# Per-layer-embedding tail: PSUM pairs reassigned to start gating earlier, and the last 64-row block handled by a split path of its own

A Trainium2 kernel in raw Bass, reviewed for correctness before it was run.

## The reference

~~~python
import jax, jax.numpy as jnp
from jax import lax
import numpy as np
D_MODEL = 1024
BATCH = 1
SEQ = 1024
DEPTH = 1
DEC_BATCH = 8
DEC_SEQ = 8
PAST_LEN = 256
PAGE_SIZE = 128
CONV_WIDTH = D_MODEL // 2
SB_HEADS = 8
SB_HEAD_DIM = 64
SB_WIDTH = SB_HEADS * SB_HEAD_DIM
KSIZE = 3
D_FF = 2816
PLE_DIM = 256
Q_BLOCK = 128
EPS = 1e-6
SB_BIAS_INIT = -6.0
IN_SIZES = [CONV_WIDTH] * 3 + [SB_WIDTH] * 3 + [D_MODEL] * 2
N_IN = sum(IN_SIZES)
IN_SPLITS = np.cumsum(IN_SIZES)[:-1].tolist()
kernel_name = "gated_shortconv_stickbreaking_convffn_decode_step"
def rms_norm(x, g):
    xf = x.astype(jnp.float32)
    y = xf * lax.rsqrt(jnp.mean(xf * xf, axis=-1, keepdims=True) + EPS)
    return (y * g.astype(jnp.float32)).astype(x.dtype)
def causal_dwconv(u, prev, w, b=None):
    t = u.shape[1]
    full = jnp.concatenate([prev.astype(u.dtype), u], axis=1)
    y = w[0] * full[:, 0:t]
    for j in range(1, KSIZE):
        y = y + w[j] * full[:, j:j + t]
    if b is not None:
        y = y + b
    return y, full[:, t:]
def sb_block(q, k, v, bias, q_pos, k_pos):
    z = jnp.einsum('bqhd,bkhd->bhqk', q.astype(jnp.float32), k.astype(jnp.float32)) * (SB_HEAD_DIM ** -0.5)
    z = z + bias.astype(jnp.float32)[None, :, None, None]
    mask = k_pos[None, :] < q_pos[:, None]
    log_beta = jax.nn.log_sigmoid(z)
    log_keep = jnp.where(mask, jax.nn.log_sigmoid(-z), 0.0)
    later = lax.cumsum(log_keep, axis=3, reverse=True) - log_keep
    a = jnp.where(mask, jnp.exp(log_beta + later), 0.0)
    return jnp.einsum('bhqk,bkhd->bqhd', a, v.astype(jnp.float32))
def stick_breaking(q, k, v, bias):
    t = q.shape[1]
    off = k.shape[1] - t
    outs = []
    for s in range(0, t, Q_BLOCK):
        e = min(s + Q_BLOCK, t)
        kend = off + e
        q_pos = off + jnp.arange(s, e)
        k_pos = jnp.arange(kend)
        outs.append(sb_block(q[:, s:e], k[:, :kend], v[:, :kend], bias, q_pos, k_pos))
    return jnp.concatenate(outs, axis=1)
def trunk_layer(x, p, k_past, v_past, conv_prev, ffn_prev,
                g_pre_mix, w_in, w_conv_a, w_a, w_b, sb_bias, w_o, g_post_mix,
                g_pre_ffn, w_up, w_conv_f, b_conv_f, w_down, g_post_ffn,
                w_ple, g_ple_gate, w_ple_gate, g_post_ple):
    bsz, t, _ = x.shape
    h = rms_norm(x, g_pre_mix)
    cb, cc, ch, q, k, v, ga, gb = jnp.split(h @ w_in, IN_SPLITS, axis=-1)
    conv_u, conv_state = causal_dwconv(cc * ch, conv_prev, w_conv_a)
    y_a = (cb * conv_u) @ w_a
    q = q.reshape(bsz, t, SB_HEADS, SB_HEAD_DIM)
    k = k.reshape(bsz, t, SB_HEADS, SB_HEAD_DIM)
    v = v.reshape(bsz, t, SB_HEADS, SB_HEAD_DIM)
    k_all = jnp.concatenate([k_past.astype(k.dtype), k], axis=1)
    v_all = jnp.concatenate([v_past.astype(v.dtype), v], axis=1)
    o = stick_breaking(q, k_all, v_all, sb_bias).astype(x.dtype).reshape(bsz, t, SB_WIDTH)
    y_b = o @ w_b
    merged = jax.nn.sigmoid(ga) * y_a + jax.nn.sigmoid(gb) * y_b
    x = x + rms_norm(merged @ w_o, g_post_mix)
    up, ffn_state = causal_dwconv(rms_norm(x, g_pre_ffn) @ w_up, ffn_prev, w_conv_f, b_conv_f)
    gate, val = jnp.split(up, 2, axis=-1)
    x = x + rms_norm((jax.nn.gelu(gate) * val) @ w_down, g_post_ffn)
    e = (p @ w_ple) * jax.nn.sigmoid(rms_norm(x, g_ple_gate) @ w_ple_gate)
    x = x + rms_norm(e, g_post_ple)
    return x, k, v, conv_state, ffn_state
def setup_inputs(seed: int = 0) -> dict:
    key = jax.random.key(seed)
    ks = iter(jax.random.split(key, 40))
    f32 = jnp.float32
    n_pages = PAST_LEN // PAGE_SIZE
    n_used = DEC_BATCH * n_pages
    n_pool = n_used + n_used // 4
    def nrm(shape, scale=1.0):
        return jax.random.normal(next(ks), shape, f32) * scale
    def gain(shape):
        return 1.0 + 0.05 * jax.random.normal(next(ks), shape, f32)
    x_prompt = nrm((BATCH, SEQ, D_MODEL))
    x_sample = nrm((DEC_BATCH, DEC_SEQ, D_MODEL))
    cache_k = nrm((DEPTH, n_pool, PAGE_SIZE, SB_HEADS, SB_HEAD_DIM))
    cache_v = nrm((DEPTH, n_pool, PAGE_SIZE, SB_HEADS, SB_HEAD_DIM))
    state_conv = nrm((DEPTH, DEC_BATCH, KSIZE - 1, CONV_WIDTH))
    state_ffn_conv = nrm((DEPTH, DEC_BATCH, KSIZE - 1, 2 * D_FF))
    page_table = jax.random.permutation(next(ks), n_pool)[:n_used].reshape(DEC_BATCH, n_pages).astype(jnp.int32)
    p_prompt = nrm((DEPTH, BATCH, SEQ, PLE_DIM))
    p_sample = nrm((DEPTH, DEC_BATCH, DEC_SEQ, PLE_DIM))
    return {
        "x_prompt": x_prompt, "x_sample": x_sample,
        "cache_k": cache_k, "cache_v": cache_v,
        "state_conv": state_conv, "state_ffn_conv": state_ffn_conv,
        "page_table": page_table, "p_prompt": p_prompt, "p_sample": p_sample,
        "g_pre_mix": gain((DEPTH, D_MODEL)),
        "w_in": nrm((DEPTH, D_MODEL, N_IN), D_MODEL ** -0.5),
        "w_conv_a": nrm((DEPTH, KSIZE, CONV_WIDTH), KSIZE ** -0.5),
        "w_a": nrm((DEPTH, CONV_WIDTH, D_MODEL), CONV_WIDTH ** -0.5),
        "w_b": nrm((DEPTH, SB_WIDTH, D_MODEL), SB_WIDTH ** -0.5),
        "sb_bias": SB_BIAS_INIT + nrm((DEPTH, SB_HEADS), 0.1),
        "w_o": nrm((DEPTH, D_MODEL, D_MODEL), D_MODEL ** -0.5),
        "g_post_mix": gain((DEPTH, D_MODEL)),
        "g_pre_ffn": gain((DEPTH, D_MODEL)),
        "w_up": nrm((DEPTH, D_MODEL, 2 * D_FF), D_MODEL ** -0.5),
        "w_conv_f": nrm((DEPTH, KSIZE, 2 * D_FF), KSIZE ** -0.5),
        "b_conv_f": nrm((DEPTH, 2 * D_FF), 0.01),
        "w_down": nrm((DEPTH, D_FF, D_MODEL), D_FF ** -0.5),
        "g_post_ffn": gain((DEPTH, D_MODEL)),
        "w_ple": nrm((DEPTH, PLE_DIM, D_MODEL), PLE_DIM ** -0.5),
        "g_ple_gate": gain((DEPTH, D_MODEL)),
        "w_ple_gate": nrm((DEPTH, D_MODEL, D_MODEL), D_MODEL ** -0.5),
        "g_post_ple": gain((DEPTH, D_MODEL)),
    }
def reference(x_prompt, x_sample, cache_k, cache_v, state_conv, state_ffn_conv, page_table,
              p_prompt, p_sample, g_pre_mix, w_in, w_conv_a, w_a, w_b, sb_bias, w_o, g_post_mix,
              g_pre_ffn, w_up, w_conv_f, b_conv_f, w_down, g_post_ffn,
              w_ple, g_ple_gate, w_ple_gate, g_post_ple):
    n_pages = PAST_LEN // PAGE_SIZE
    nb_p = x_prompt.shape[0]
    nb_s = x_sample.shape[0]
    xp, xs = x_prompt, x_sample
    kp_l, vp_l, cp_l, fp_l = [], [], [], []
    ks_l, vs_l, cs_l, fs_l = [], [], [], []
    for i in range(DEPTH):
        lw = (g_pre_mix[i], w_in[i], w_conv_a[i], w_a[i], w_b[i], sb_bias[i], w_o[i], g_post_mix[i],
              g_pre_ffn[i], w_up[i], w_conv_f[i], b_conv_f[i], w_down[i], g_post_ffn[i],
              w_ple[i], g_ple_gate[i], w_ple_gate[i], g_post_ple[i])
        empty_kv = jnp.zeros((nb_p, 0, SB_HEADS, SB_HEAD_DIM), xp.dtype)
        xp, kp, vp, cp, fp = trunk_layer(
            xp, p_prompt[i], empty_kv, empty_kv,
            jnp.zeros((nb_p, KSIZE - 1, CONV_WIDTH), xp.dtype),
            jnp.zeros((nb_p, KSIZE - 1, 2 * D_FF), xp.dtype), *lw)
        k_past = cache_k[i][page_table].reshape(nb_s, n_pages * PAGE_SIZE, SB_HEADS, SB_HEAD_DIM)
        v_past = cache_v[i][page_table].reshape(nb_s, n_pages * PAGE_SIZE, SB_HEADS, SB_HEAD_DIM)
        xs, ksm, vsm, csm, fsm = trunk_layer(
            xs, p_sample[i], k_past, v_past, state_conv[i], state_ffn_conv[i], *lw)
        kp_l.append(kp); vp_l.append(vp); cp_l.append(cp); fp_l.append(fp)
        ks_l.append(ksm); vs_l.append(vsm); cs_l.append(csm); fs_l.append(fsm)
    return (xp, xs,
            jnp.stack(kp_l), jnp.stack(vp_l), jnp.stack(cp_l), jnp.stack(fp_l),
            jnp.stack(ks_l), jnp.stack(vs_l), jnp.stack(cs_l), jnp.stack(fs_l))
_drawn_inputs = setup_inputs
def setup_inputs(seed=0):
    import zlib
    import numpy as np
    out = dict(_drawn_inputs(seed))
    spreads = {}
    factors = {'sb_bias': 8.0, 'b_conv_f': 7.739, 'g_ple_gate': 5.719}
    for name, (base, spread) in spreads.items():
        noise = np.random.default_rng([zlib.crc32(name.encode()), seed]).standard_normal(out[name].shape)
        drawn = base * np.exp(spread * noise) if base else spread * noise
        out[name] = __import__('jax').numpy.asarray(drawn.astype(out[name].dtype))
    for name, factor in factors.items():
        out[name] = (out[name] * factor).astype(out[name].dtype)
    return out
~~~

## The kernel before

This version passed the check below.

Parts that the change does not touch are left out, as marked.

~~~python
from contextlib import ExitStack, contextmanager
import concourse.bass as bass
from concourse import mybir
F32 = mybir.dt.float32
F32R = mybir.dt.float32r
I32 = mybir.dt.int32
ALU = mybir.AluOpType
ACT = mybir.ActivationFunctionType
ds = bass.ds
P = 128
D = 1024
KD = D // P
SEQ = 1024
NB, NT = 8, 8
NS = NB * NT
TOK = SEQ + NS
GROUPS = [(0, 384), (384, 384), (768, 320)]
NG = 3
BLK = SEQ // P
CW = 512
NC4 = CW // P
FF = 2816
NFF = FF // P
PLE = 256
PAGES = 2
EPS = 1e-6
SCALE = 64 ** -0.5
BIG = 1.0e30
UW = SEQ + 2 + NB * (NT + 2)
US = SEQ + 2
STEPS = [None] + [(qh, c, i, h) for qh in range(2) for c in range(qh, -1, -1) for i in range(4) for h in range(2)]
NSTEP = len(STEPS)
SAMPLE = 0
STATE_SLOT = 12
SAMPLE_SLOT = 13
SLOTS = NSTEP + 3
IN_FILL = 21
PIECES = IN_FILL * KD // SLOTS
assert PIECES * SLOTS == IN_FILL * KD
AHEAD = 1
FILL_AT = {(KD * i + KD - 1) // PIECES: i for i in range(IN_FILL)}
M_ITER = 13
PM_ITER = 12
# ... lines 44 to 48 left out
MASKED = [s for s in range(NSTEP) if step_shape(s)[1] is not None]
VALUES = [list(range(s, s + 4)) for s in range(1, NSTEP, 4)]
VALUES_AT = {g[-1] + 3: i for i, g in enumerate(VALUES)}
OUT_AT = {VALUES[i][-1] + 3: i for i in (1, 5)}
NVAL = 2 * len(VALUES)
# ... lines 54 to 61 left out
ENDS = job_ends()
J_OUT = NC4 * 10 + 8
J_UP = J_OUT + KD
J_LAST = J_UP + 64
LAST_UP = J_LAST - 3
WIDE0, WIDE1 = ENDS[J_OUT], ENDS[-1]
LAST0 = ENDS[J_LAST - 1]
NBK = BLK + 1
N_OUT, N_X, N_Y, N_Z, N_E = (NBK * i for i in range(5))
# ... lines 71 to 91 left out
def build(nc, inp, out, gate_spill, x1_spill, x2_spill):
    with ExitStack() as ctx:
        def sem(name):
            return ctx.enter_context(nc.semaphore(name))
        BASE = 16512
        TOP = 229368
# ... lines 98 to 114 left out
        ACTS = 8 * TOK * 4
        R1, R2, R3 = 0, 2 * ACTS, 4 * ACTS
        RTOP = TOP - BASE
# ... lines 118 to 206 left out
        ug, uv = a.take("ug", [P, UW]), a.take("uv", [P, UW])
        cg, cv = a.take("cg", [P, TOK]), a.take("cv", [P, TOK])
        fw = a.take("fw", [P, 2, 2, 20])
        fso = a.take("fso", [P, 2, 2, 18])
        fsot = a.take("fsot", [72, P])
        x2l = at("x2l", [P, KD, TOK], R3T, F32R)
        junk2 = at("junk2", [P, 512], R3T + ACTS).bitcast(mybir.dt.bfloat16)
        ch0 = at("ch0", [P, TOK], 163840, F32R)
        cl0 = at("cl0", [P, TOK], 169984, F32R)
        def first_branch(t, k):
            return (ch0 if t is ch else cl0)[:, :] if k == 0 and t in (ch, cl) else t[:, k, :]
        def f(t):
            return t.bitcast(F32)
        pairs = [nc.alloc_psum_tensor(f"pair{i}", [P, 1024], F32) for i in range(4)]
        banks = [pairs[i // 2][:, i % 2 * 512:i % 2 * 512 + 512] for i in range(8)]
        turn = pairs[3]
        def out_pair(b):
            return pairs[2 - b % 3]
        PAIR1 = 3 * 10 * NC4
        def unit_bank(u):
            if u < PAIR1:
                return banks[u % 2]
            if u < WIDE0:
                return banks[(2, 3, 6, 7, 0, 1)[(u - PAIR1) % 6]]
            return banks[(4, 5, 2, 3, 0, 1)[(u - WIDE0) % 6]]
        sb_ = banks[3:5]
        pb_ = banks[5:7]
        mb_ = banks[6:8]
        ob_ = banks[7]
        xb_ = banks[2]
        x_in = [sem(f"x_in{b}") for b in range(NBK)]
        const_in = sem("const_in")
        page_in = sem("page_in")
        raw_in = [sem("raw_in0"), sem("raw_in1")]
        pk_in = [sem("pk_in0"), sem("pk_in1")]
        pv_in = sem("pv_in")
        cwr_in = sem("cwr_in")
# ... lines 244 to 259 left out
        g_acc0 = sem("g_acc0")
        g_lo = sem("g_lo")
        g_wl = sem("g_wl")
        a_hi = sem("a_hi")
        a_x0n, a_x0h = sem("a_x0n"), sem("a_x0h")
        a_m = sem("a_m")
        a_keep, a_beta, a_wT = (sem(n) for n in ("a_keep", "a_beta", "a_wT"))
        a_self = sem("a_self")
        a_qk = sem("a_qk")
        a_x = sem("a_x")
        a_xhi = sem("a_xhi")
        a_kv, a_u, a_gt = sem("a_kv"), sem("a_u"), sem("a_gt")
        a_gelu = sem("a_gelu")
        a_no, a_nx, a_ny, a_nz, a_ne = (sem(n) for n in ("a_no", "a_nx", "a_ny", "a_nz", "a_ne"))
        a_hx = sem("a_hx")
        a_ph = sem("a_ph")
        a_gate = sem("a_gate")
        a_gh = sem("a_gh")
        d_lo = sem("d_lo")
        d_unit = sem("d_unit")
        d_x0, d_x0l = sem("d_x0"), sem("d_x0l")
        d_u, d_c = sem("d_u"), sem("d_c")
        d_h = sem("d_h")
        d_self = sem("d_self")
        d_qbd = sem("d_qbd")
        d_qk = sem("d_qk")
        d_far, d_left, d_w = (sem(n) for n in ("d_far", "d_left", "d_w"))
        d_so = sem("d_so")
        d_t = sem("d_t")
        d_x = sem("d_x")
        d_xlo = sem("d_xlo")
        d_mrg = sem("d_mrg")
        d_cg = sem("d_cg")
        d_act = sem("d_act")
        d_eps = sem("d_eps")
        d_nrm, d_x1, d_bl = (sem(n) for n in ("d_nrm", "d_x1", "d_bl"))
        d_ny, d_x2, d_rz, d_xl = (sem(n) for n in ("d_ny", "d_x2", "d_rz", "d_xl"))
# ... lines 297 to 312 left out
        NPOOL = ck.shape[0]
# ... lines 314 to 335 left out
        IN_COLS = [(3 * CW, P), (4 * CW, P), (5 * CW, P), (CW, P), (2 * CW, P), (0, P),
                   (6 * CW, 2 * P), (6 * CW + P, 2 * P), (6 * CW + D, 2 * P), (6 * CW + D + P, 2 * P)]
        NIN = len(IN_COLS)
        NJOBS = NIN * NC4 + 8 + 8 + 4 + 60 + 2 + 2 + 2
        def block_rows(b):
            return P if b < BLK else NS
        def group_blocks(g):
            return range(3 * g, 3 * g + 3)
        def span(b):
            return slice(b * P, b * P + block_rows(b))
        def part(t, g):
# ... lines 347 to 362 left out
        def _(sp):
            def hold(sem_, value):
                sp.wait_ge(sem_, value)
                sp.sem_inc(sp_held, 1)
            job = Count()
            def load(parts, free=None):
# ... lines 369 to 373 left out
                for dst, src in parts(raw[s]):
                    sp.dma_start(dst, src).then_inc(raw_in[s], 16)
                job.step()
            def tall(w, col):
# ... lines 378 to 393 left out
            def broadcast(dst, gain, done):
                sp.dma_start(dst[:, :], inp[gain].rearrange("l d -> (l d)").partition_broadcast(P)).then_inc(done, 16)
            def x_start(b):
                dst = xn[:, b, :] if b < BLK else xlast[0:NS, :]
                sp.dma_start(dst, xp[:, b, :] if b < BLK else xsm).then_inc(x_in[b], 16)
            x_start(0)
            broadcast(g_mix, "g_pre_mix", g_mix_in)
# ... lines 401 to 406 left out
            for b in range(5, NBK):
                x_start(b)
            sp.dma_start(bias[:, :], inp["sb_bias"].rearrange("l h -> (l h)").partition_broadcast(P)).then_inc(const_in, 16)
            sp.dma_start(pgt[:, :], inp["page_table"].rearrange("b g -> (b g)").rearrange("(o n) -> o n", o=1)).then_inc(page_in, 16)
            hold(page_in, 16)
            miscn = Count()
            def rows_in(c):
                sp.dma_start(cwr[0:2 * NB, :], st_c[:, ds(c * P, P)]).then_inc(cwr_in, 16)
                sp.dma_start(cwr[2 * NB:2 * NB + 3, :], wc[:, ds(c * P, P)]).then_inc(cwr_in, 16)
            def cached(c, q, dst, src, done):
                for i in range(4):
                    e = 4 * q + i
                    page = sp.value_load(pgt[0:1, e:e + 1], min_val=0, max_val=NPOOL - 1)
                    sp.dma_start(dst(q, i), src[ds(page, 1), :, ds(c * P, P)].rearrange("o p d -> p (o d)")).then_inc(done, 16)
            def keys(c, q):
                cached(c, q, lambda q, i: pk[:, q % 2, i, :], ck, pk_in[q % 2])
# ... lines 423 to 431 left out
            gtn = Count()
            def pair(c, last):
                load(in_job(c, 2))
                hold(p_m, miscn.at(2))
# ... lines 436 to 480 left out
            def gates(m, s):
                for h in range(2):
                    sp.dma_start(gat[2 * s + h][:, :], gate_spill[ds(h * KD + m, 1), :, :].rearrange("o p t -> p (o t)")).then_inc(gat_in[s], 16)
            gates(0, 0)
            gates(1, 1)
# ... lines 486 to 491 left out
            for k in range(3):
                load(row(w_o, k))
            def natural(b, prompt, sample):
                return prompt[:, b, :] if b < BLK else sample
            def spilled(t, b):
                return t[b:b + 1, 0:block_rows(b), :].rearrange("o p d -> p (o d)")
            def x_block(b):
                sp.dma_start(xb[b % 2][0:block_rows(b), :], natural(b, xp, xsm)).then_inc(xb_in[b % 2], 16)
            def up_rows(pr, misc):
                if misc is not None:
                    hold(p_m, misc)
                for i in range(4):
                    r, col = 20 * i, ds((pr * 2 + i // 2) * P + i % 2 * FF, P)
                    sp.dma_start(fr[r:r + 16, :], st_f[:, col]).then_inc(cwr_in, 16)
                    sp.dma_start(fr[r + 16:r + 19, :], wf[:, col]).then_inc(cwr_in, 16)
                    sp.dma_start(fr[r + 19:r + 20, :], inp["b_conv_f"][:, col]).then_inc(cwr_in, 16)
            hold(p_unit, ENDS[J_OUT - 1])
            hold(d_mrg, 8 * NG)
# ... lines 510 to 522 left out
            for b in range(NBK):
                hold(d_x1, b + 1)
                sp.dma_start(spilled(x1_spill, b), x1[b % 2][0:block_rows(b), :]).then_inc(x1_out[b % 2], 16)
                if b + 2 < NBK:
                    x_block(b + 2)
# ... lines 528 to 531 left out
            hold(d_nrm, NBK)
            sp.dma_start(pn[:, 0:BLK, :], pp).then_inc(p_in, 16)
            sp.dma_start(pn[0:NS, BLK, :], psm).then_inc(p_in, 16)
            mf = Count()
            mf.base = NC4 * PM_ITER
# ... lines 537 to 553 left out
            load(wide(w_down, 18, 512))
            sp.dma_start(gains[:, :], inp["g_ple_gate"].rearrange("l (k p) -> p (l k)", p=P), allow_slow_non_contiguous=True).then_inc(gains_in, 16)
            load(wide(w_down, 20, 0))
            load(wide(w_down, 20, 512))
            hold(p_unit, ENDS[LAST_UP])
            for k in range(6):
                sp.dma_start(wraw[k][:, :], w_gate[:, k:k + 1, :].rearrange("p o n -> p (o n)")).then_inc(gate_in[k], 16)
            for i in range(2):
                hold(x1_out[i], 16 * ((NBK - i + 1) // 2))
            broadcast(g_ffn, "g_post_ffn", g_in[1])
            def x1_block(b):
                sp.dma_start(xr[b % 2][0:block_rows(b), :], spilled(x1_spill, b)).then_inc(xr_in[b % 2], 16)
            def x2_block(b):
                hold(d_x2, b + 1)
                sp.dma_start(spilled(x2_spill, b), x2[b % 2][0:block_rows(b), :]).then_inc(x2_out[b % 2], 16)
                if b + 2 < NBK:
                    x1_block(b + 2)
            def x2_again(b):
                hold(x2_out[b % 2], 16 * (b // 2 + 1))
                sp.dma_start(x3[0:block_rows(b), :], spilled(x2_spill, b)).then_inc(x3_in, 16)
            x1_block(0)
            x1_block(1)
            load(row(w_gate, 6))
            load(row(w_gate, 7))
            x2_block(0)
            x2_block(1)
            load(wide(w_ple, 0, 0), (g_wl, 7))
            load(wide(w_ple, 0, 512), (g_wl, 8))
            assert job.base == NJOBS, job.base
            hold(g_wl, 9)
            x2_again(0)
            for b in range(NBK):
                if b + 2 < NBK:
                    x2_block(b + 2)
                hold(d_out, b + 1)
                rows_ = block_rows(b)
                sp.dma_start(natural(b, yp_o, ys_o), e_[b % 2][0:rows_, :]).then_inc(y_out[b % 2], 16)
                if b + 1 < NBK:
                    x2_again(b + 1)
            hold(y_out[0], 16 * 5)
            hold(y_out[1], 16 * 4)
            hold(so_out, 16 * (NC4 * 2 + 22 * 4))
        @block.gpsimd
        def _(pool):
            me = Count()
            def then(ins):
                ins.then_inc(g_self, 1)
                pool.wait_ge(g_self, me.step())
            g = nc.gpsimd
            then(g.memset(ident[:, :], 0.0))
            g.affine_select(out=ident[:, :], in_=ident[:, :], compare_op=ALU.not_equal, fill=1.0, base=0,
                            pattern=[[-1, P]], channel_multiplier=1).then_inc(g_const, 1)
            then(g.memset(far[:, :], 0.0))
            g.affine_select(out=far[:, :], in_=far[:, :], compare_op=ALU.is_gt, fill=-BIG, base=0,
                            pattern=[[-1, P]], channel_multiplier=1).then_inc(g_const, 1)
            then(g.memset(farh[:, :, :, :], 1.0))
            then(g.affine_select(out=farh[:, :, :, :], in_=farh[:, :, :, :], compare_op=ALU.is_gt, fill=0.0, base=0,
                                 pattern=[[-NT, 2], [-2 * NT, NB], [-1, NT]], channel_multiplier=1))
            then(g.affine_select(out=farh[:, :, :, :], in_=farh[:, :, :, :], compare_op=ALU.is_gt, fill=0.0, base=NT,
                                 pattern=[[NT, 2], [2 * NT, NB], [0, NT]], channel_multiplier=-1))
            then(g.tensor_tensor(sfar[:, :].rearrange("p (b t) -> p b t", t=NT), farh[:, 0, :, :], farh[:, 1, :, :], ALU.add))
            g.tensor_scalar(sfar[:, :], sfar[:, :], -1.0, BIG, ALU.add, ALU.mult).then_inc(g_const, 1)
            then(g.memset(hrow[:, :], 1.0))
            then(g.affine_select(out=hrow[:, :], in_=hrow[:, :], compare_op=ALU.is_ge, fill=0.0, base=-NT,
# ... lines 618 to 622 left out
            g.tensor_copy(hsel[:, 1:2], hrow[:, 0:1])
            g.tensor_scalar(hsel[:, 0:1], hrow[:, 0:1], -1.0, 1.0, ALU.mult, ALU.add).then_inc(g_const, 1)
            g.memset(qpad[:, :], 0.0)
            g.memset(qbd[:, :, :, :], 0.0).then_inc(g_const, 1)
            pool.wait_ge(p_o, NBK)
            pool.wait_ge(d_nrm, NBK)
            g.memset(y[:, :, :], 0.0).then_inc(g_acc0, 1)
            def low(j, hi, lo):
                pool.wait_ge(a_hi, j + 1)
                g.tensor_tensor(lo[:, :], raw[j % 2][:, :], f(hi[:, :]), ALU.subtract).then_inc(g_wl, 1)
            pool.wait_ge(d_lo, J_LAST + 1)
            for k in range(6):
# ... lines 635 to 642 left out
        def _(act):
# ... lines 644 to 657 left out
            def whi():
                s = job.base % 2
                act.wait_ge(raw_in[s], rawn[s].step(32))
                if job.base >= 2:
                    act.wait_ge(p_unit, ends(job.base - 2))
                s_.activation(wh[s][:, :], raw[s][:, :], ACT.Copy).then_inc(a_hi, 1)
                job.step()
            pmn = Count()
            def evac(ops, done=None, b=None):
# ... lines 667 to 674 left out
                ins.then_inc(a_m, 1)
            def tables(name):
                s_.preload_act_table_set(name)
            tables("natural_log_exp_and_others")
# ... lines 679 to 684 left out
            def x0_root(b, n):
                r = xst[:, 16 + b:16 + b + n]
                then(s_.activation(r, xst[:, b:b + n], ACT.Ln, scale=1.0 / D, bias=xst[:, 40:41]))
                s_.activation(r, r, ACT.Exp, scale=-0.5).then_inc(a_x0n, 1)
            def x0_high(b):
                for j in range(2):
                    act.wait_ge(p_x0, 2 * b + j + 1)
                    src = x0_pair(b)[:, 512 * j:512 * j + 512].rearrange("p (k n) -> p k n", n=P)[:, :, 0:block_rows(b)]
                    s_.activation(xh[:, 4 * j:4 * j + 4, span(b)], src, ACT.Copy).then_inc(a_x0h, 1)
            act.wait_ge(d_eps, 1)
            x0_square(0)
# ... lines 696 to 716 left out
            vno, soo, att = Count(), Count(), Count()
            def pair(c, first, last=False):
                def unit_in(j, gr):
                    u = unit_of(j, gr, first)
# ... lines 721 to 918 left out
            def rows():
                evac(lambda b: [(fw[:, :, :, :], b[:, 0:80].rearrange("p (u h n) -> p u h n", u=2, h=2))])
            def summed_squares(src, junk, col, rows_, done):
                then(s_.activation(junk[0:rows_, :], src, ACT.Square, accum_out=st[0:rows_, col:col + 1]))
                r = st[0:rows_, 45 + col:46 + col]
                then(s_.activation(r, st[0:rows_, col:col + 1], ACT.Ln, scale=1.0 / D, bias=st[0:rows_, 100:101]))
                s_.activation(r, r, ACT.Exp, scale=-0.5).then_inc(done, 1)
            def high(b, dst, n):
                for j in range(2):
                    act.wait_ge(p_tx, 2 * n + j + 1)
                    src = turn[:, 512 * j:512 * j + 512].rearrange("p (k n) -> p k n", n=P)[:, :, 0:block_rows(b)]
                    s_.activation(dst[:, 4 * j:4 * j + 4, span(b)], src, ACT.Copy).then_inc(a_hx, 1)
            for k in range(1, KD):
                whi_to(wout[k][0], ENDS[J_OUT])
# ... lines 933 to 948 left out
            for i in range(2 * NG):
                act.wait_ge(p_p, i + 1)
                gr, k = i // 2, i % 2
                w = GROUPS[gr][1]
                s_.activation(part(ph[:, k, :], gr), turn[:, i % 2 * 512:i % 2 * 512 + w], ACT.Copy).then_inc(a_ph, 1)
            unit.base = WIDE0
            cgn, acn = Count(), Count()
# ... lines 956 to 1008 left out
            def gate_hi(k):
# ... lines 1010 to 1012 left out
                then(s_.activation(raw_, raw_, ACT.Copy, scale=gains[:, k:k + 1]))
                s_.activation(wgate[k][0][:, :], raw_, ACT.Copy).then_inc(a_gh, 1)
            def gate_last(k, turn_):
                s = k % 2
# ... lines 1017 to 1020 left out
                act.wait_ge(p_unit, ENDS[J_LAST + 1])
                s_.activation(wgate[k][0][:, :], raw[s][:, :], ACT.Copy).then_inc(a_hi, 1)
                job.step()
            gate_hi(0)
# ... lines 1025 to 1034 left out
            act.wait_ge(so_out, soo.at())
            def y_first(b):
                r = block_rows(b)
                act.wait_ge(p_ty, b + 1)
                summed_squares(turn[0:r, :], junk2, N_Y + b, r, a_ny)
            def y_second(b):
                r = block_rows(b)
                act.wait_ge(d_x2, b + 1)
                summed_squares(x2[b % 2][0:r, :], junk2, N_Z + b, r, a_nz)
            def sigmoid(b):
                r = block_rows(b)
                tables("sigmoid_and_others")
                act.wait_ge(p_g, b + 1)
                act.wait_ge(d_rz, b + 1)
                if b >= 2:
                    act.wait_ge(y_out[b % 2], 16 * (b // 2))
                else:
                    act.wait_ge(g_wl, 10)
                s_.activation(e_[b % 2][0:r, :], pairs[b % 2][0:r, :], ACT.Sigmoid, scale=st[0:r, 45 + N_Z + b:46 + N_Z + b]).then_inc(a_gate, 1)
                tables("natural_log_exp_and_others")
            def e_squares(b):
                r = block_rows(b)
                act.wait_ge(d_e, b + 1)
                summed_squares(e_[b % 2][0:r, :], junk2, N_E + b, r, a_ne)
            y_first(0)
            y_second(0)
            high(0, x2h, NBK)
            y_first(1)
            gate_last(6, 1)
            gate_last(7, 1)
            y_second(1)
            for b in range(NBK):
                if b + 1 < NBK:
                    high(b + 1, x2h, NBK + b + 1)
                if b == 0:
                    whi_to(wh[0], ENDS[J_LAST + 1])
                    whi_to(wh[1], ENDS[J_LAST + 1])
                    assert job.base == NJOBS, job.base
                if b + 2 < NBK:
                    y_first(b + 2)
                if b:
                    e_squares(b - 1)
                sigmoid(b)
                if b + 2 < NBK:
                    y_second(b + 2)
            e_squares(NBK - 1)
        @block.vector
        def _(dve):
            v = nc.vector
            me = Count()
            job, unit, xhn = Count(), Count(), Count()
            def then(ins):
                ins.then_inc(d_self, 1)
                dve.wait_ge(d_self, me.step())
            def wlo():
                s = job.base % 2
                dve.wait_ge(a_hi, job.step())
                v.tensor_tensor(wl[s][:, :], raw[s][:, :], f(wh[s][:, :]), ALU.subtract).then_inc(d_lo, 1)
            def bank(gr):
                u = unit.base
                dve.wait_ge(p_unit, unit.step())
                return unit_bank(u)[:, 0:GROUPS[gr][1]]
            then(v.memset(xst[:, :], 1.0))
            v.memset(xst[:, 40:41], EPS).then_inc(d_eps, 1)
            def x0_scaled(b, n, nth):
                m, t, r = (xst[:, i:i + n] for i in (32, 36, 16 + b))
# ... lines 1101 to 1107 left out
                for i in range(b, b + n):
                    rows = block_rows(i)
                    x = xn[:, i, :] if i < BLK else xlast[0:NS, :]
                    v.scalar_tensor_tensor(out=x, in0=x, scalar=xst[0:rows, 16 + i:17 + i], in1=g_mix[0:rows, :],
                                           op0=ALU.mult, op1=ALU.mult).then_inc(d_x0, 1)
            def x0_low(b):
                for j in range(2):
                    dve.wait_ge(a_x0h, 2 * b + j + 1)
                    src = x0_pair(b)[:, 512 * j:512 * j + 512].rearrange("p (k n) -> p k n", n=P)[:, :, 0:block_rows(b)]
                    v.tensor_tensor(xl[:, 4 * j:4 * j + 4, span(b)], src, f(xh[:, 4 * j:4 * j + 4, span(b)]), ALU.subtract).then_inc(d_x0l, 1)
            x0_scaled(0, 1, 1)
            x0_scaled(1, 1, 2)
# ... lines 1120 to 1145 left out
            def backwards(x):
                return bass.AP(x.tensor, x.offset + x.shape[1] - 1, [x.ap[0], (-1, x.shape[1])])
            def pair(c, first, last=False):
                def unit_in(j, gr):
                    u = unit_of(j, gr, first)
                    dve.wait_ge(p_unit, unit.at(u + 1))
                    return banks[u % 2][:, 0:GROUPS[gr][1]]
                def rest(lo, j, hi, gr):
                    b = unit_in(j, gr)
                    v.tensor_tensor(part(lo[:, :], gr), b, part(f(hi[:, :]), gr), ALU.subtract).then_inc(d_qk, 1)
                def q_low(gr):
                    dve.wait_ge(a_qk, qkn.step())
# ... lines 1158 to 1210 left out
                def fill(i):
# ... lines 1212 to 1238 left out
                    else:
                        cc = part(cout[:, ds(c, 1), :].rearrange("p o t -> p (o t)"), gr)
                        v.tensor_tensor(cc, cc, b, ALU.mult).then_inc(d_c, 1)
                for n in range(SLOTS):
                    for j in (n, n + 1) if n % 2 else (n,) if n == SAMPLE else ():
# ... lines 1244 to 1373 left out
            def p_low(i):
                gr, k = i // 2, i % 2
                w = GROUPS[gr][1]
                dve.wait_ge(a_ph, i + 1)
                v.tensor_tensor(part(pl[:, k, :], gr), turn[:, i % 2 * 512:i % 2 * 512 + w], part(f(ph[:, k, :]), gr), ALU.subtract).then_inc(d_pl, 1)
            mf = Count()
            mf.base = NC4 * M_ITER
# ... lines 1381 to 1391 left out
            def into(u, grs=range(NG)):
                for gr in grs:
                    b = bank(gr)
                    for d, cols in padded(u, gr):
                        ins = v.tensor_copy(d, like(b[:, cols], d))
                    ins.then_inc(d_unit, 1)
                if NG - 1 in grs:
                    dve.wait_ge(d_unit, unit.at())
            def taps(pr, h):
                return [fw[:, pr, h, 16 + j:17 + j] for j in range(3)], fw[:, pr, h, 19:20]
# ... lines 1402 to 1415 left out
            def times():
                dve.wait_ge(a_gelu, gln.step())
                v.tensor_tensor(cg[:, :], cg[:, :], cv[:, :], ALU.mult).then_inc(d_act, 1)
                acn.step()
            def act_lo(k, fh=fh, fl=fl):
                dve.wait_ge(a_xhi, xhn.step())
                v.tensor_tensor(fl[:, k, :], cg[:, :], f(fh[:, k, :]), ALU.subtract).then_inc(d_xlo, 1)
            def down_unit(m, gr):
                b = bank(gr)
                yy = part(y[:, m, :], gr)
                v.tensor_tensor(yy, yy, b, ALU.add).then_inc(d_unit, 1)
            def ffn(first):
                if first:
# ... lines 1429 to 1508 left out
            def y_chain(b):
                r = block_rows(b)
                x = x2[b % 2][0:r, :]
                dve.wait_ge(a_ny, b + 1)
                then(root(N_Y + b, r))
                if b >= 2:
                    dve.wait_ge(x2_out[b % 2], 16 * (b // 2))
                    dve.wait_ge(p_tx, 2 * NBK + 2 * (b - 1))
                v.scalar_tensor_tensor(out=x, in0=turn[0:r, :], scalar=scale_of(N_Y + b, r), in1=g_ffn[0:r, :],
                                       op0=ALU.mult, op1=ALU.mult).then_inc(d_ny, 1)
                dve.wait_ge(xr_in[b % 2], 16 * (b // 2 + 1))
                dve.wait_ge(d_ny, b + 1)
                v.tensor_tensor(x, x, xr[b % 2][0:r, :], ALU.add).then_inc(d_x2, 1)
            def z_root(b):
                dve.wait_ge(a_nz, b + 1)
                root(N_Z + b, block_rows(b)).then_inc(d_rz, 1)
            def product(b):
                r = block_rows(b)
                dve.wait_ge(a_gate, b + 1)
                dve.wait_ge(p_ple, b + 1)
                v.tensor_tensor(e_[b % 2][0:r, :], e_[b % 2][0:r, :], pairs[2][0:r, :], ALU.mult).then_inc(d_e, 1)
            def finish(b):
                r = block_rows(b)
                e = e_[b % 2][0:r, :]
                dve.wait_ge(a_ne, b + 1)
                then(root(N_E + b, r))
                v.scalar_tensor_tensor(out=e, in0=e, scalar=scale_of(N_E + b, r), in1=g_ple[0:r, :],
                                       op0=ALU.mult, op1=ALU.mult).then_inc(d_ne, 1)
                dve.wait_ge(x3_in, 16 * (b + 1))
                dve.wait_ge(d_ne, b + 1)
                v.tensor_tensor(e, e, x3[0:r, :], ALU.add).then_inc(d_out, 1)
            dve.wait_ge(g_in[1], 16)
            dve.wait_ge(g_in[2], 16)
            def add_down(gr, ms):
                for m in ms:
                    down_unit(m, gr)
            add_down(0, range(KD))
            add_down(1, range(2))
            y_chain(0)
            add_down(1, range(2, KD))
            z_root(0)
            low(0, x2h, x2l, NBK, d_xl)
            add_down(2, range(KD))
            y_chain(1)
            z_root(1)
            for b in range(NBK):
                if b + 1 < NBK:
                    low(b + 1, x2h, x2l, NBK + b + 1, d_xl)
                if b:
                    product(b - 1)
                if b + 2 < NBK:
                    y_chain(b + 2)
                if b:
                    finish(b - 1)
                if b + 2 < NBK:
                    z_root(b + 2)
            product(NBK - 1)
            finish(NBK - 1)
        @block.tensor
        def _(pe):
            t_ = nc.tensor
            job, unit, mis, att = Count(), Count(), Count(), Count()
            def free_bank():
                u = unit.base
                if WIDE0 <= u < WIDE0 + 6:
                    pe.wait_ge(d_nrm, NBK - 2 + (u - WIDE0) // 2)
                elif WIDE0 <= u < WIDE1:
                    pe.wait_ge(d_unit, unit.at(-5))
                elif u == PAIR1 + 3:
                    pe.wait_ge(a_m, mis.at())
                elif u == PAIR1 + 4:
                    pe.wait_ge(a_gt, 12 * NC4)
                elif u >= PAIR1 + 6:
                    pe.wait_ge(d_unit, unit.at(-5))
                unit.step()
                return unit_bank(u)
# ... lines 1585 to 1595 left out
            def tall(s, k):
                return wh[s][:, k * P:(k + 1) * P], wl[s][:, k * P:(k + 1) * P]
            def tile(gr, s, hi, lo, ks=range(KD), k0=0):
                products(gr, [(*tall(s, k), part(first_branch(hi, k - k0), gr), part(first_branch(lo, k - k0), gr)) for k in ks])
            def misc():
# ... lines 1601 to 1618 left out
            def pair(c):
# ... lines 1620 to 1704 left out
                def new_keys():
                    pe.wait_ge(d_qbd, qn.step(2))
                    t_.matmul(sbank[:, PAGES * P:PAGES * P + NS], flat, ks[:, :], start=False, stop=True, skip_group_check=True).then_inc(p_s, 1)
                if first:
                    x0_turn(0)
# ... lines 1710 to 1878 left out
            TOGETHER = 5
            H_TURN = {(3, 2): 0, (3, 7): 1, (4, 5): 2, (5, 3): 3, (6, 1): 4, (6, 7): 5, (7, 6): 6, (8, 6): 7}
            def h_turn(b):
                x_turn(b, b, hn[b % 2], (d_h, b + 1), (d_bl, 2 * b) if b else (a_m, mis.at()))
            def rows_by(o, b, k, hi, lo, w, first, last, w0=0):
                h, l = hi[:, k, span(b)], lo[:, k, span(b)]
                for i, (x, t) in enumerate(((h, 0), (h, 1), (l, 0))):
# ... lines 1886 to 1893 left out
            for k in range(TOGETHER):
                begin_job()
                pe.wait_ge(d_mrg, NG * k + NG)
                for b in range(3):
                    if b and k == 0:
                        pe.wait_ge(d_unit, WIDE0)
                    out_rows(b, k)
                if k == 4:
# ... lines 1902 to 1934 left out
            def p_turned(i):
# ... lines 1936 to 1945 left out
                ins.then_inc(p_p, 1)
            def tile_with(gr, s, then_=lambda k: None):
                b = free_bank()[:, 0:GROUPS[gr][1]]
                for k in range(KD):
# ... lines 1950 to 1991 left out
            def y_turn(b):
                r = block_rows(b)
                pe.wait_ge(d_unit, LAST0 + KD * (b // 3 + 1))
                if b:
                    pe.wait_ge(d_xl, 2 * b)
                else:
                    pe.wait_ge(a_m, mis.at())
                for k in range(KD):
                    ins = turned(turn[0:r, k * P:(k + 1) * P], y[:, k, span(b)])
                ins.then_inc(p_ty, 1)
            def x2_turn(b):
                x_turn(b, NBK + b, x2[b % 2], (d_x2, b + 1), (d_ny, b + 1))
            pe.wait_ge(d_xlo, xlo.at(2))
            for gr in range(NG):
                for m in range(KD):
                    if gr == 0 and m % 4 == 0:
                        pe.wait_ge(d_lo, J_LAST + 1 + m // 4)
                    last_down(gr, m)
                    if gr == 1 and m == 1:
                        y_turn(0)
                    if gr == 2 and m == 0:
                        x2_turn(0)
                    if gr == 2 and m == 3:
                        y_turn(1)
            def gate_rows(b, k):
                ins = rows_by(pairs[b % 2], b, k, x2h, x2l, lambda t, c: wgate[k][t][:, 512 * c:512 * c + 512], k == 0, k == KD - 1)
                if k == KD - 1:
                    ins.then_inc(p_g, 1)
            def ple_rows(b, k):
                ins = rows_by(pairs[2], b, k, ph, pl, lambda t, c: (wh, wl)[t][c][:, k * 512:(k + 1) * 512], k == 0, k == 1)
                if k == 1:
                    ins.then_inc(p_ple, 1)
            X2_AT, Y_AT = [3, 4, 3, 3] + [2] * 5, [6, 7, 7, 7] + [6] * 5
            pe.wait_ge(d_unit, WIDE1)
            for b in range(NBK):
                if b >= 2:
                    pe.wait_ge(a_gate, b - 1)
                pe.wait_ge(d_xl, 2 * (b + 1))
                for k in range(KD):
                    if b == 0:
                        pe.wait_ge(g_wl, k + 1)
                    gate_rows(b, k)
                    if k == X2_AT[b] and b + 1 < NBK:
                        x2_turn(b + 1)
                    if k == Y_AT[b] and b + 2 < NBK:
                        y_turn(b + 2)
                    if b == 1 and k == 3:
                        pe.wait_ge(g_wl, 10)
                        for i in range(2):
                            ple_rows(0, i)
                if b:
                    pe.wait_ge(d_e, b)
                    for i in range(2):
                        ple_rows(b, i)
PAIR_SELF = 15
FFN_SELF = 10
_INS = ["x_prompt", "x_sample", "cache_k", "cache_v", "state_conv", "state_ffn_conv", "page_table", "p_prompt",
        "p_sample", "g_pre_mix", "w_in", "w_conv_a", "w_a", "w_b", "sb_bias", "w_o", "g_post_mix", "g_pre_ffn",
        "w_up", "w_conv_f", "b_conv_f", "w_down", "g_post_ffn", "w_ple", "g_ple_gate", "w_ple_gate", "g_post_ple"]
_OUTS = [("y_prompt", (1, SEQ, D)), ("y_sample", (NB, NT, D)),
         ("k_prompt", (1, 1, SEQ, 8, 64)), ("v_prompt", (1, 1, SEQ, 8, 64)),
         ("conv_prompt", (1, 1, 2, CW)), ("ffn_conv_prompt", (1, 1, 2, 2 * FF)),
         ("k_sample", (1, NB, NT, 8, 64)), ("v_sample", (1, NB, NT, 8, 64)),
         ("conv_sample", (1, NB, 2, CW)), ("ffn_conv_sample", (1, NB, 2, 2 * FF))]
def kernel(**inputs):
    import numpy as np
    import concourse.bacc as bacc
    from concourse.bass_utils import run_bass_kernel_spmd
    nc = bacc.Bacc("TRN2", target_bir_lowering=False, num_devices=1)
    arrays, inp, out = {}, {}, {}
    for name in _INS:
        arrays[f"in_{name}"] = np.ascontiguousarray(inputs[name])
        inp[name] = nc.dram_tensor(f"in_{name}", arrays[f"in_{name}"].shape, mybir.dt.from_np(arrays[f"in_{name}"].dtype),
                                   kind="ExternalInput").ap()
    for name, shape in _OUTS:
        out[name] = nc.dram_tensor(f"out_{name}", shape, F32, kind="ExternalOutput").ap()
    gate_spill = nc.dram_tensor("gate_spill", (2 * KD, P, TOK), F32).ap()
    x1_spill = nc.dram_tensor("x1_spill", (BLK + 1, P, D), F32).ap()
    x2_spill = nc.dram_tensor("x2_spill", (BLK + 1, P, D), F32).ap()
# ... lines 2071 to 2074 left out
~~~

## The change

The final stage computes `e = (p @ w_ple) * sigmoid(rms_norm(x) @ w_ple_gate)`, normalises it and adds the residual, block by block. The change gives the gate products pairs 2 and 1 and the PLE products pair 0, so block 0's gate matmuls can begin while the last four down-projection units still drain. The sample block of 64 rows leaves the common loop: its gate is done in two 512-column halves and its PLE product in three pieces. Sigmoid, product, sum of squares and gain of one piece then overlap the matmuls of the next, which shortens the exposed tail.

~~~diff
--- before.py
+++ after.py
@@ -221,8 +221,14 @@
         banks = [pairs[i // 2][:, i % 2 * 512:i % 2 * 512 + 512] for i in range(8)]
         turn = pairs[3]
         def out_pair(b):
             return pairs[2 - b % 3]
+        def gate_pair(b):
+            return pairs[2 - b % 2]
+        ple_pair = pairs[0]
+        PIECE = [(0, 512), (512, 768), (768, 1024)]
+        def ple_piece(i):
+            return (ple_pair[0:NS, 0:512], ple_pair[0:NS, 512:768], gate_pair(BLK - 1)[0:NS, 0:256])[i]
         PAIR1 = 3 * 10 * NC4
         def unit_bank(u):
             if u < PAIR1:
                 return banks[u % 2]
@@ -274,8 +280,9 @@
         a_hx = sem("a_hx")
         a_ph = sem("a_ph")
         a_gate = sem("a_gate")
         a_gh = sem("a_gh")
+        a_sum, d_sum = sem("a_sum"), sem("d_sum")
         d_lo = sem("d_lo")
         d_unit = sem("d_unit")
         d_x0, d_x0l = sem("d_x0"), sem("d_x0l")
         d_u, d_c = sem("d_u"), sem("d_c")
@@ -581,17 +588,18 @@
             load(wide(w_ple, 0, 512), (g_wl, 8))
             assert job.base == NJOBS, job.base
             hold(g_wl, 9)
             x2_again(0)
-            for b in range(NBK):
+            for b in range(BLK):
                 if b + 2 < NBK:
                     x2_block(b + 2)
                 hold(d_out, b + 1)
-                rows_ = block_rows(b)
-                sp.dma_start(natural(b, yp_o, ys_o), e_[b % 2][0:rows_, :]).then_inc(y_out[b % 2], 16)
-                if b + 1 < NBK:
-                    x2_again(b + 1)
-            hold(y_out[0], 16 * 5)
+                sp.dma_start(yp_o[:, b, :], e_[b % 2][:, :]).then_inc(y_out[b % 2], 16)
+                x2_again(b + 1)
+            for h in range(2):
+                hold(d_out, NBK + h)
+                sp.dma_start(ys_o[:, 512 * h:512 * h + 512], e_[0][0:NS, 512 * h:512 * h + 512]).then_inc(y_out[0], 16)
+            hold(y_out[0], 16 * 6)
             hold(y_out[1], 16 * 4)
             hold(so_out, 16 * (NC4 * 2 + 22 * 4))
         @block.gpsimd
         def _(pool):
@@ -1049,9 +1057,9 @@
                 if b >= 2:
                     act.wait_ge(y_out[b % 2], 16 * (b // 2))
                 else:
                     act.wait_ge(g_wl, 10)
-                s_.activation(e_[b % 2][0:r, :], pairs[b % 2][0:r, :], ACT.Sigmoid, scale=st[0:r, 45 + N_Z + b:46 + N_Z + b]).then_inc(a_gate, 1)
+                s_.activation(e_[b % 2][0:r, :], gate_pair(b)[0:r, :], ACT.Sigmoid, scale=st[0:r, 45 + N_Z + b:46 + N_Z + b]).then_inc(a_gate, 1)
                 tables("natural_log_exp_and_others")
             def e_squares(b):
                 r = block_rows(b)
                 act.wait_ge(d_e, b + 1)
@@ -1073,12 +1081,32 @@
                 if b + 2 < NBK:
                     y_first(b + 2)
                 if b:
                     e_squares(b - 1)
-                sigmoid(b)
+                if b < BLK:
+                    sigmoid(b)
                 if b + 2 < NBK:
                     y_second(b + 2)
-            e_squares(NBK - 1)
+            def last_block():
+                e, gate = e_[0][0:NS, :], gate_pair(BLK)[0:NS, :]
+                tables("sigmoid_and_others")
+                act.wait_ge(d_rz, NBK)
+                act.wait_ge(y_out[0], 16 * (BLK // 2))
+                for h in range(2):
+                    act.wait_ge(p_g, NBK + h)
+                    cols = slice(512 * h, 512 * h + 512)
+                    s_.activation(e[:, cols], gate[:, cols], ACT.Sigmoid,
+                                  scale=st[0:NS, 45 + N_Z + BLK:46 + N_Z + BLK]).then_inc(a_gate, 1)
+                tables("natural_log_exp_and_others")
+                for i, (c0, c1) in enumerate(PIECE):
+                    act.wait_ge(d_e, NBK + i)
+                    s_.activation(junk2[0:NS, c0:c1], e[:, c0:c1], ACT.Square, accum_out=st[0:NS, 101 + i:102 + i]).then_inc(a_sum, 1)
+                act.wait_ge(a_sum, 3)
+                act.wait_ge(d_sum, 2)
+                r = st[0:NS, 45 + N_E + BLK:46 + N_E + BLK]
+                then(s_.activation(r, st[0:NS, 103:104], ACT.Ln, scale=1.0 / D, bias=st[0:NS, 105:106]))
+                s_.activation(r, r, ACT.Exp, scale=-0.5).then_inc(a_ne, 1)
+            last_block()
         @block.vector
         def _(dve):
             v = nc.vector
             me = Count()
@@ -1525,9 +1553,9 @@
             def product(b):
                 r = block_rows(b)
                 dve.wait_ge(a_gate, b + 1)
                 dve.wait_ge(p_ple, b + 1)
-                v.tensor_tensor(e_[b % 2][0:r, :], e_[b % 2][0:r, :], pairs[2][0:r, :], ALU.mult).then_inc(d_e, 1)
+                v.tensor_tensor(e_[b % 2][0:r, :], e_[b % 2][0:r, :], ple_pair[0:r, :], ALU.mult).then_inc(d_e, 1)
             def finish(b):
                 r = block_rows(b)
                 e = e_[b % 2][0:r, :]
                 dve.wait_ge(a_ne, b + 1)
@@ -1553,18 +1581,55 @@
             z_root(1)
             for b in range(NBK):
                 if b + 1 < NBK:
                     low(b + 1, x2h, x2l, NBK + b + 1, d_xl)
-                if b:
+                if 0 < b < BLK:
                     product(b - 1)
                 if b + 2 < NBK:
                     y_chain(b + 2)
-                if b:
+                if 0 < b < BLK:
                     finish(b - 1)
                 if b + 2 < NBK:
                     z_root(b + 2)
-            product(NBK - 1)
-            finish(NBK - 1)
+            def last_block():
+                e, times_gain = e_[0][0:NS, :], xr[1][0:NS, :]
+                first_sum, both_sums, m, t = (st[0:NS, i:i + 1] for i in (104, 105, 110, 111))
+                r = scale_of(N_E + BLK, NS)
+                def piece(i):
+                    c0, c1 = PIECE[i]
+                    dve.wait_ge(a_gate, NBK + (1 if i else 0))
+                    dve.wait_ge(p_ple, NBK + i)
+                    v.tensor_tensor(e[:, c0:c1], e[:, c0:c1], ple_piece(i), ALU.mult).then_inc(d_e, 1)
+                def gained(c0, c1, pieces):
+                    dve.wait_ge(d_e, BLK + pieces)
+                    v.tensor_tensor(times_gain[:, c0:c1], e[:, c0:c1], g_ple[0:NS, c0:c1], ALU.mult).then_inc(d_ne, 1)
+                dve.wait_ge(d_x2, NBK)
+                piece(0)
+                gained(0, 512, 1)
+                piece(1)
+                dve.wait_ge(a_sum, 1)
+                v.tensor_scalar(first_sum, st[0:NS, 101:102], 1.0 / D, EPS, ALU.mult, ALU.add).then_inc(d_sum, 1)
+                piece(2)
+                dve.wait_ge(a_sum, 2)
+                dve.wait_ge(d_sum, 1)
+                v.tensor_scalar(both_sums, st[0:NS, 102:103], 1.0 / D, first_sum, ALU.mult, ALU.add).then_inc(d_sum, 1)
+                gained(512, 1024, 3)
+                dve.wait_ge(a_sum, 3)
+                dve.wait_ge(d_sum, 2)
+                then(v.tensor_scalar(m, st[0:NS, 103:104], 1.0 / D, both_sums, ALU.mult, ALU.add))
+                dve.wait_ge(a_ne, NBK)
+                then(v.tensor_scalar(t, r, r, m, ALU.mult, ALU.mult))
+                then(v.tensor_scalar(t, t, -0.5, 1.5, ALU.mult, ALU.add))
+                then(v.tensor_scalar(r, t, r, None, ALU.mult))
+                dve.wait_ge(x3_in, 16 * NBK)
+                dve.wait_ge(d_ne, BLK + 2)
+                for h in range(2):
+                    cols = slice(512 * h, 512 * h + 512)
+                    v.scalar_tensor_tensor(out=e[:, cols], in0=times_gain[:, cols], scalar=r, in1=x3[0:NS, cols],
+                                           op0=ALU.mult, op1=ALU.add).then_inc(d_out, 1)
+            product(BLK - 1)
+            finish(BLK - 1)
+            last_block()
         @block.tensor
         def _(pe):
             t_ = nc.tensor
             job, unit, mis, att = Count(), Count(), Count(), Count()
@@ -2013,18 +2078,39 @@
                         x2_turn(0)
                     if gr == 2 and m == 3:
                         y_turn(1)
             def gate_rows(b, k):
-                ins = rows_by(pairs[b % 2], b, k, x2h, x2l, lambda t, c: wgate[k][t][:, 512 * c:512 * c + 512], k == 0, k == KD - 1)
+                ins = rows_by(gate_pair(b), b, k, x2h, x2l, lambda t, c: wgate[k][t][:, 512 * c:512 * c + 512], k == 0, k == KD - 1)
                 if k == KD - 1:
                     ins.then_inc(p_g, 1)
             def ple_rows(b, k):
-                ins = rows_by(pairs[2], b, k, ph, pl, lambda t, c: (wh, wl)[t][c][:, k * 512:(k + 1) * 512], k == 0, k == 1)
+                ins = rows_by(ple_pair, b, k, ph, pl, lambda t, c: (wh, wl)[t][c][:, k * 512:(k + 1) * 512], k == 0, k == 1)
                 if k == 1:
                     ins.then_inc(p_ple, 1)
             X2_AT, Y_AT = [3, 4, 3, 3] + [2] * 5, [6, 7, 7, 7] + [6] * 5
-            pe.wait_ge(d_unit, WIDE1)
-            for b in range(NBK):
+            def cols_by(o, k, hi, lo, w, first, last):
+                h, l = hi[:, k, span(BLK)], lo[:, k, span(BLK)]
+                t_.matmul(o, h, w(0), start=first, stop=False, skip_group_check=True)
+                t_.matmul(o, h, w(1), start=False, stop=False, skip_group_check=True)
+                return t_.matmul(o, l, w(0), start=False, stop=last, skip_group_check=True)
+            def last_block():
+                pe.wait_ge(a_gate, BLK - 1)
+                pe.wait_ge(d_xl, 2 * NBK)
+                for c0 in (0, 512):
+                    for k in range(KD):
+                        ins = cols_by(gate_pair(BLK)[0:NS, c0:c0 + 512], k, x2h, x2l, lambda t: wgate[k][t][:, c0:c0 + 512], k == 0, k == KD - 1)
+                    ins.then_inc(p_g, 1)
+                pe.wait_ge(d_e, BLK)
+                pe.wait_ge(a_gate, BLK)
+                for i, (c0, c1) in enumerate(PIECE):
+                    for k in range(2):
+                        o = k * 512 + c0 % 512
+                        ins = cols_by(ple_piece(i), k, ph, pl, lambda t: (wh, wl)[t][c0 // 512][:, o:o + c1 - c0], k == 0, k == 1)
+                    ins.then_inc(p_ple, 1)
+            pe.wait_ge(d_unit, WIDE1 - 4)
+            for b in range(BLK):
+                if b == 1:
+                    pe.wait_ge(d_unit, WIDE1)
                 if b >= 2:
                     pe.wait_ge(a_gate, b - 1)
                 pe.wait_ge(d_xl, 2 * (b + 1))
                 for k in range(KD):
@@ -2042,8 +2128,9 @@
                 if b:
                     pe.wait_ge(d_e, b)
                     for i in range(2):
                         ple_rows(b, i)
+            last_block()
 PAIR_SELF = 15
 FFN_SELF = 10
 _INS = ["x_prompt", "x_sample", "cache_k", "cache_v", "state_conv", "state_ffn_conv", "page_table", "p_prompt",
         "p_sample", "g_pre_mix", "w_in", "w_conv_a", "w_a", "w_b", "sb_bias", "w_o", "g_post_mix", "g_pre_ffn",
~~~

## The check

The check is the build for the chip, then a run in the instruction-level simulator with its race detector on. The run must end, and the outputs must be finite and agree with the reference within bounds. The ways it can end:

A. it passes
B. a data race: two accesses to the same memory (SBUF, PSUM or DRAM) that nothing orders, a PSUM bank conflict among them
C. a semaphore race: a wait that different increments can meet, or an increment or clear that is not ordered with a wait and can change what the wait sees
D. deadlock or hang: instructions wait on each other for ever, whether the build finds the cycle, the simulator stops, or the run times out
E. NaN or inf turns up in an output or on the way
F. wrong values: finite, but they differ from the reference by more than the check allows
G. a read of memory that was never written or still holds another tile's data, or an access out of bounds
H. the build refuses the kernel: no space, an operand or instruction that the hardware rules do not allow, or a check of the builder such as low-precision accumulation
I. the chip stops the program with an error

## The review, before the run

**Early start on pair 2.** The PE now waits only for `d_unit >= WIDE1 - 4` before block 0.
- The wide region has 44 up jobs of 3 units and 22 down jobs of 12 units, which is 396 units, a multiple of 6.
- With the rotation `(4, 5, 2, 3, 0, 1)`, the last four units sit in banks 2, 3, 0, 1. Banks 4 and 5 are drained, and they are `gate_pair(0)`.
- Pairs 1 and 0 are first touched at `b == 1`, after the full `WIDE1` wait. Turns use pair 3, outside the rotation.

Safe, with no bank shared between PE and DVE.

**Steady loop, b = 0..7.** `gate_pair` still alternates, so `a_gate >= b - 1` covers the sigmoid of block b-2. `ple_pair` reuse waits on `d_e >= b`. `x2_turn(8)` still happens at b = 7. No turn was issued at b = 8 before, so none is lost.

**PSUM in the last block.**
- Gate 8 takes pair 2 after `a_gate >= 7`, which is block 6's sigmoid.
- PLE pieces 0 and 1 use banks 0 and 1 after `d_e >= 8`.
- Piece 2 uses bank 2 after `a_gate >= 8`, which is block 7's sigmoid.
- Each half or piece has its own bank, so a `start` clears nobody else's written bits. A reader of one piece never meets the PE writing the next.

**Counts.**

| Semaphore | After block 7 | Last block reaches | Waits |
|---|---|---|---|
| `p_g` | 8 | 9, 10 | 9, 10 |
| `a_gate` | 8 | 9, 10 | 9, 10 |
| `p_ple` | 8 | 9, 10, 11 | 9, 10, 11 |
| `d_e` | 8 | 9, 10, 11 | 9, 10, 11 |
| `d_ne` | 8 | 9, 10 | 10 |
| `a_ne` | 8 | 9 | 9 |
| `d_out` | 8 | 9, 10 | 9, 10 |

`y_out[0]` gets four stores plus two halves, 96 = 16 * 6. `y_out[1]` gets 64. `x3_in` reaches 144 through `x2_again(8)`, issued after `d_out >= 8`, so `x3` is free.

**Deadlock.** DVE piece 1 needs the second sigmoid, which needs only the PE. DVE then waits `a_sum >= 1`, and that square needs only piece 0. `a_sum >= 2` needs piece 1, already issued. ACT waits for `d_sum >= 2`, issued before DVE waits for `a_ne`. No cycle.

**SBUF reuse.**
- `times_gain` is `xr[1]`. Its last load is block 7, and its last read is ordered by `dve.wait_ge(d_x2, NBK)`. Block 8 uses `xr[0]`.
- `e_[0]` is free after `y_out[0] >= 64`, the store of block 6.
- The final overwrite of `e` follows `a_sum >= 3` (ACT's reads) and `d_ne >= 10` (DVE's own reads).
- Concurrent accesses to `e` touch disjoint columns or are both reads.
- `junk2` is 1024 bf16 wide, and its previous writer was waited for with `then`.

**Same-engine dependences.** The Trainium skill's VectorE page says the pipeline drain does not make a read-after-write safe. Each such pair has a wait here: `d_e` before `gained`, `d_sum` 1 and 2 along the sums, `then` through the Newton step, and `d_ne` before the final overwrite reads `times_gain`. ACT waits for `a_sum >= 3` before its Ln.

**Indices and numerics.**
- Weight slices `o = k * 512 + c0 % 512` with half `c0 // 512` match the old layout; piece 2 reads columns 256:512 of the second half.
- The hi/lo products are the same three.
- `s0/D + EPS`, then `s1/D`, then `s2/D` is the mean plus epsilon, followed by the same root and one correction step.
- `(e*g)*r + x3` equals the old result up to rounding.

**Least trust.** Columns 101 to 105, 110 and 111 of `st`. Its declared width and the temporaries of `root` are in omitted code. Sums and roots visibly occupy 0 to 89 and epsilon is at 100. Sharing with `root` would still be ordered, because the last root finishes before piece 0. Only a width under 112 would break the build. A lesser doubt is `tensor_scalar` mixing an immediate and a pointer scalar, which should be allowed.

Chances: A 0.86, B 0.04, C 0.01, D 0.02, E 0.01, F 0.02, G 0.01, H 0.03, I 0.00.

Forecast: A

## The result

The version passed the check. It also gave the right result on a Trainium2 chip.

## Which parts matter

Each of these was run through the same check:

- the change without its part at lines 1053 to 1529 (from `s_.activation(e_[b % 2][0:r, :], pairs[b % 2][0:r, :], ACT.Sigmoid, sc`) of the kernel before: failed with a data race ("PsumBankConflict: PSUM bank conflict (core 0): PE WRITE(pair0) and the earlier Activation READ(pair0) both use PSUM bank 0, partitions 0-31, and nothing orders them: the earlier instruction is Activation instruction #993 and engine PE is only synchronized with Activation instructions through #989. Two engines may not access one 2048-byte PSUM bank within the same 32-partition quadrant at the same time, reads included and whether or not their bytes overlap (here partitions 0-127 on Activation and 0-127 on PE): the bank is one single-ported RAM per partiti")
- the change without its part at lines 1565 to 2017 (from `product(NBK - 1)`) of the kernel before: failed with a data race ("PsumBankConflict: PSUM bank conflict (core 0): DVE READ(pair0) and the earlier PE WRITE(pair0) both use PSUM bank 0, partitions 0-31, and nothing orders them: the earlier instruction is PE instruction #9909 and engine DVE is only synchronized with PE instructions through #9890. Two engines may not access one 2048-byte PSUM bank within the same 32-partition quadrant at the same time, reads included and whether or not their bytes overlap (here partitions 0-127 on PE and 0-127 on DVE): the bank is one single-ported RAM per partition and the hardware does no")
- the change without its part at lines 2021 to 2046 (from `ins = rows_by(pairs[2], b, k, ph, pl, lambda t, c: (wh, wl)[t][c][:, k`) of the kernel before: failed with a data race ("PsumBankConflict: PSUM bank conflict (core 0): PE WRITE(pair2) and the earlier Activation READ(pair2) both use PSUM bank 4, partitions 0-31, and nothing orders them: the earlier instruction is Activation instruction #993 and engine PE is only synchronized with Activation instructions through #989. Two engines may not access one 2048-byte PSUM bank within the same 32-partition quadrant at the same time, reads included and whether or not their bytes overlap (here partitions 0-127 on Activation and 0-127 on PE): the bank is one single-ported RAM per partiti")

## Why

**The pair reassignment holds only as a set.** In the steady loop four lines name the new pairs: `gate_rows` writes `gate_pair(b)`, the sigmoid reads `gate_pair(b)`, `ple_rows` writes `ple_pair`, and `product` reads `ple_pair`. Gates alternate between pairs 2 and 1, and PLE stays in pair 0. The `a_gate` and `d_e` waits in the steady loop did not change, so they are right only while these sets stay disjoint.

The first PLE write shows it. `ple_rows(0, i)` runs at `b == 1 and k == 3`, after `pe.wait_ge(g_wl, 10)`. No `a_gate` wait precedes it in the loop, because `pe.wait_ge(a_gate, b - 1)` starts at `b >= 2`. It may therefore run beside the sigmoid of block 0, which is safe only in another pair.

Two of the runs put both in one pair:
- With the old readers (and ACT's old last block), the sigmoid of block 0 reads pair 0, where PLE now writes. The tool reported `PE WRITE(pair0)` against `Activation READ(pair0)`.
- With the old `ple_rows` and loop, PLE goes to pair 2, which is `gate_pair(0)`. The tool reported `PE WRITE(pair2)` against `Activation READ(pair2)`.

Both messages name Activation instruction #993, with the PE synchronized only through #989, which fits the same sigmoid met from both sides. The second run also restored the full `pe.wait_ge(d_unit, WIDE1)`, so the early start did not cause it.

In the third run `gate_rows` goes back to `pairs[b % 2]`, and the end of DVE's program to its old two calls. Gate 0 then lands in pair 0 after only the `WIDE1 - 4` wait, while `down_unit` may still read the last units in banks 0 and 1. Gate 2 also lands in pair 0 while `product(1)` may still read PLE 1 there, and `pe.wait_ge(d_e, b)` comes only after the gate rows. The report, `DVE READ(pair0)` against `PE WRITE(pair0)`, names no block, but its instruction numbers fit the first of these reads, `down_unit` in bank 0. All three messages give partitions 0-127, so none concerns the 64-row block.

**The early start.** `unit_bank` turns through `(4, 5, 2, 3, 0, 1)`. With 396 wide units, the last four use banks 2, 3, 0, 1, so `WIDE1 - 4` leaves banks 4 and 5 drained for `gate_pair(0)`. Pairs 1 and 0 are first written after `if b == 1: pe.wait_ge(d_unit, WIDE1)`. With `WIDE1 - 5`, the read of the last unit in bank 5 would not be covered (not run).

**The last block.**
- Gate 8 enters pair 2 after `pe.wait_ge(a_gate, BLK - 1)`, the sigmoid of block 6.
- PLE pieces 0 and 1 enter pair 0 after `pe.wait_ge(d_e, BLK)`, the product of block 7.
- Piece 2 enters pair 1 after `pe.wait_ge(a_gate, BLK)`, the sigmoid of block 7.

Each gate half and each PLE piece has its own bank, so a `start` disturbs no other piece, and DVE reads one piece while the PE writes the next. Placing piece 2 beside piece 1 in bank 1 would make the PE write a bank that DVE may be reading (not run).

The column sums are chained by `a_sum` and `d_sum`, and EPS enters once, in `first_sum`. The two output stores wait for `d_out` 9 and 10, and `hold(y_out[0], 16 * 6)` counts four stores plus two halves.

**Not settled.** No run isolates the `WIDE1 - 4` wait, the piece order or the sum columns; only the full pass covers them. The unit count rests partly on `job_ends`, which is left out. Whether every wait of the last block is needed is not run either: `d_e` at 8 already implies `a_gate` at 8 through `product`.

## On a chip

This version also gave the right result on a Trainium2 chip. One good run does not cover every timing: the Trainium skill's PSUM page says the hardware does not arbitrate between two engines in one bank and quadrant, so safety rests on the waits in the code and on the simulator's bank check. How much time the earlier gate start and the split tail save is shown by nothing here.

## The review in hindsight

The forecast was right. The deciding steps were the bank rotation ("the last four units sit in banks 2, 3, 0, 1"), the line that pairs 1 and 0 are first touched after the full `WIDE1` wait, and the per-bank account of the last block. The counts of `a_gate`, `p_ple`, `d_e` and `y_out` also hold against the code.

One point was thin. The steady loop got "`ple_pair` reuse waits on `d_e >= b`", but block 0's PLE rows are issued before any such wait, with no `a_gate` wait either. What protects them from the sigmoid of block 0 is that the pairs are disjoint, and two of the runs fail where that is taken away.

"Least trust" went to the `st` columns, while the parts shown to matter were the pair names shared by three engines. The figure of 396 units was stated flatly although it depends in part on omitted code.

## What to carry to other kernels

When a change moves PSUM buffers between roles, list every writer and reader of each bank on every engine and check that all of them moved together; in the runs above, one side left behind gave a bank conflict each time. Look for accesses with no wait between them, such as the first use in a loop whose guard starts on a later trip, because their safety lies in using different banks. When a wait is relaxed by a few units, write out which banks the outstanding units hold. The Trainium skill's PSUM page asks for guarding by bank and quadrant rather than by address, so pieces meant to overlap across engines need banks, or quadrants of a bank, of their own.
